# A change to a kernel

A Trainium2 kernel in Tile. Each change is traced through the code before it is run; then its result is given, and at the end why.

## The inputs

From the reference program:

~~~python
D_MODEL = 1024
BATCH = 1
SEQ = 256
DEPTH = 1
A_HEADS = 8
A_HEAD_DIM = 128
IDX_HEADS = 8
IDX_DIM = 64
TOPK_MAX = 256
Q_BLOCK = 128
REL_BUCKETS = 32
REL_MAX_DIST = 128
B_HEADS = 8
B_HEAD_DIM = D_MODEL // B_HEADS
B_CHUNK = 64
C_HEADS = 4
C_QK_DIM = 256
C_V_DIM = 512
C_CHUNK = 128
N_GROUPS = 4
EXPERTS_PER_GROUP = 8
N_EXPERTS = N_GROUPS * EXPERTS_PER_GROUP
EXPERT_TOPK = 2
D_EXPERT = 512
EPS = 1e-6
A_WIDTH = A_HEADS * A_HEAD_DIM
B_WIDTH = B_HEADS * B_HEAD_DIM
C_QK_WIDTH = C_HEADS * C_QK_DIM
C_V_WIDTH = C_HEADS * C_V_DIM
IN_SPLITS = (A_WIDTH, A_WIDTH, A_WIDTH, IDX_HEADS * IDX_DIM, IDX_DIM, IDX_HEADS,
             B_WIDTH, B_WIDTH, B_WIDTH, B_WIDTH,
             C_QK_WIDTH, C_QK_WIDTH, C_V_WIDTH, C_V_WIDTH,
             D_MODEL, D_MODEL, D_MODEL)
N_IN = sum(IN_SPLITS)
DEPTH_2 = 2
N_A = DEPTH_2 // 2
N_B = DEPTH_2 - N_A
D_FF = ((8 * D_MODEL // 3 + 127) // 128) * 128
FFN_RES_SCALE = 0.5
D_A = 2 * D_MODEL
CHUNK = 128
SGU_GROUPS = 8
def setup_inputs(seed=0):
    out = dict(first_inputs(seed))
    for name, value in second_inputs(seed + 1).items():
        if name != "x":
            out[name + "_2"] = value
    return out
def setup_inputs(seed=0):
    import zlib
    import numpy as np
    out = dict(_drawn_inputs(seed))
    spreads = {}
    factors = {'norm2_g': 2.765,
     'hgrn_norm_g': 4.145,
     'router_group_b': 64.0,
     'router_expert_b': 8.0,
     'ffn_norm_2': 3.866,
     'mix_norm_2': 3.916,
     'a_ln_g_2': 33.074,
     'a_ln_b_2': 32.238,
     'a_b_s_2': 4.81,
     'kv_norm_2': 20.349,
     'final_norm_2': 8.328}
    for name, (base, spread) in spreads.items():
        noise = np.random.default_rng([zlib.crc32(name.encode()), seed]).standard_normal(out[name].shape)
        drawn = base * np.exp(spread * noise) if base else spread * noise
        out[name] = jnp.asarray(drawn.astype(out[name].dtype))
    for name, factor in factors.items():
        out[name] = (out[name] * factor).astype(out[name].dtype)
    return out
~~~

## The kernel

This version passes the check below. Parts that the changes do not touch are left out, as marked.

~~~python
import numpy as np
from contextlib import ExitStack, contextmanager
import concourse.bass as bass
import concourse.tile as tile
from concourse import mybir
from concourse.bass import ds
F32 = mybir.dt.float32
F32R = mybir.dt.float32r
I32 = mybir.dt.int32
U8 = mybir.dt.uint8
AF = mybir.ActivationFunctionType
OP = mybir.AluOpType
# ... lines 13 to 16 left out
S = 256
KT = D // 128
NEG = -1.0e38
REPL = -3.4e38
EPS = 1e-6
NE = 32
DE = 512
CAP = 64
DFF = 2816
NF = DFF // 128
AH = 8
BH = 8
# ... lines 29 to 35 stand in the diff
TCK = dict(schedule_with_timeline_sim=True)
def pack_b(w):
    k, n = w.shape
    return w.reshape(k // 128, 128, n // 256, 256).transpose(2, 1, 0, 3).reshape(n // 256, 128, -1)
def pack_a(w):
    k, n = w.shape
    return w.reshape(k // 512, 4, 128, n // 512, 512).transpose(3, 0, 2, 1, 4).reshape(-1, 128, 2048)
def pack_o(w):
    k = w.shape[0]
# ... lines 45 to 47 left out
def constants():
    p = np.arange(128)
    out = {}
    ident = np.eye(128, dtype=np.float32)
    out["ident"] = ident
    out["anti"] = np.ascontiguousarray(ident[::-1])
# ... lines 54 to 57 left out
    for i in range(7):
        c = 1 << i
        m = (s // (2 * c) == t // (2 * c)) & ((s // c) % 2 == 0)
        lev.append(m[:, (p // c) % 2 == 1])
# ... lines 62 to 75 left out
    oh = np.zeros((128, 384), np.float32)
    oh[bucket, np.arange(384)] = 1.0
    out["bucket"] = oh
    sel = np.zeros((128, 136), np.float32)
    sel[:64, :64] = sel[:64, 64:128] = np.eye(64)
    sel[64:72, 128:] = np.eye(8)
    out["sel"] = sel
    out["before"] = (s < t).astype(np.float32)
    out["upto"] = (s <= t).astype(np.float32)
    out["iota"] = np.broadcast_to(np.arange(128, dtype=np.float32), (128, 128)).copy()
# ... lines 86 to 88 left out
CONST_1 = ["cneg", "sel", "dec", "cos", "sin", "bucket"]
CONST_0 = ["ident", "anti"]
CONST_M = ["before", "i2", "iota"]
# ... lines 92 to 95 left out
def pack(inp):
# ... lines 97 to 99 left out
    a["k0"] = cat_consts(CONST_0, cs)
# ... lines 101 to 104 left out
    a["ks"] = cat_consts(CONST_S, cs)
# ... lines 106 to 133 left out
    eg = g("expert_w_gate")[0].reshape(NE, 2, 4, 128, 512).transpose(0, 1, 3, 2, 4).reshape(NE, 2, 128, 2048)
    eu = g("expert_w_up")[0].reshape(NE, 2, 4, 128, 512).transpose(0, 1, 3, 2, 4).reshape(NE, 2, 128, 2048)
    ed = g("expert_w_down")[0].reshape(NE, 4, 128, 2, 512).transpose(0, 3, 2, 1, 4).reshape(NE, 2, 128, 2048)
# ... lines 137 to 143 left out
    a["w_su"] = pack_a(aw[:, :2048])
    a["ln_g"] = g("a_ln_g_2")
    a["ln_b"] = g("a_ln_b_2")
    a["w_s"] = g("a_w_s_2")[0].transpose(2, 0, 1).reshape(128, -1)
    a["b_s"] = g("a_b_s_2")[0].T
    a["w_so"] = pack_o(g("a_w_out_2")[0])
    kv = g("w_kv_2").reshape(8, 128, 512).transpose(1, 0, 2)
    a["w_kv"] = kv.reshape(128, 2, 4 * 512).transpose(1, 0, 2)
    a["w_q"] = pack_b(g("b_w_q_2")[0])
# ... lines 153 to 159 stand in the diff
        self.nhalf = 0
        self.whx = None
        self.res = self.edge = self.rest = None
        self.nfront = FRONT
        self.ready = []
        self.ahead = []
        self.jobs = []
        self.behind = None
        self.steps = iter(())
        self.nunit = 0
    def pad(self, pool, n, name):
        pool.tile([128, n // 4], F32, name=name)
    def dbg(self, name, ap):
        if name in self.dbgs:
            if self.res is not None:
# ... lines 175 to 179 left out
                self.res = self.edge = self.rest = None
            self.nc.sync.dma_start(self.dbgs[name], ap)
    def stage(self, ap, n=2048):
        if self.ahead:
            return self.ahead.pop(0)
        ws = self.stg.tile([128, 2048], F32, name="ws", bufs=WS)
        self.nc.sync.dma_start(ws[:, :n], ap)
        return ws
    def whl(self, shape, dt, last):
        return self.stg.tile(shape, dt, name="whd", bufs=1) if last else self.stg.tile(shape, dt, name="whl", bufs=WHL - 1)
    def load_ahead(self, aps):
        self.ahead = [self.stage(ap) for ap in aps]
# ... lines 192 to 195 left out
    def load_split(self, ap, kt, n=2048):
        nc = self.nc
        ws = self.stage(ap, n)
# ... lines 199 to 203 left out
        parts = []
        for i in range(2):
# ... lines 206 to 212 left out
            src = ws[:, i * m:i * m + m]
# ... lines 214 to 216 left out
            for ins, other in zip((w1, w2), behind or ()):
                if other is not None:
                    self.no_sync(ins, other)
            self.last_split = w1, w2
            parts.append((wh, wl))
# ... lines 222 to 225 left out
        def get(k, c0=0, c1=w):
            o = (k % per) * w
            return tuple(p[:, o + c0:o + c1] for p in parts[k // per])
# ... lines 229 to 235 left out
    def unit_b(self, ap, hi, lo, kt=KT, n=2, mid=None):
        w = self.weights(ap, kt)
        ps = self.psum.tile([128, n, S], F32, name="mm", tag="mm", bufs=4)
        for j in range(n):
            for k in range(kt):
                ins = self.mm3(ps[:, j], *w(k, j * 128, j * 128 + 128), hi[:, k], lo[:, k], k == 0, k == kt - 1)
                if j and k == 0 and mid is not None:
                    self.no_sync(ins, after)
# ... lines 244 to 246 left out
    def mms(self, n=1, tag="mm"):
        ps = [self.psum.tile([128, 512], F32, name=tag, tag=tag, bufs=4) for _ in range(n)]
        return ps if n > 1 else ps[0]
    def block_a(self, aps, hi, lo, mid=None, between=None):
        ps = self.mms(2)
        last = 4 * len(aps) - 1
# ... lines 253 to 266 left out
    def unit_o(self, acc, ap, pairs, first, last, mid=None):
        w = self.weights(ap, 2)
        if last:
            order = [(k, t, h) for t in range(2) for h in range(2) for k in range(2)]
        else:
            order = [(k, t, h) for k in range(2) for t in range(2) for h in range(2)]
        def mms(k, t, h):
            ts = slice(t * 128, t * 128 + 128)
            return self.mm3(acc[t][h], pairs[k][0][:, ts], pairs[k][1][:, ts], *w(k, h * 512, h * 512 + 512), first and k == 0, last and k == 1)
# ... lines 276 to 283 left out
    def evac(self, out, src, scale=None):
# ... lines 285 to 295 left out
    def rms(self, junk, name="rs"):
        nc = self.nc
        ss = self.small.tile([128, 2], F32, name="ss", bufs=2)
        rs = self.small.tile([128, 2], F32, name=name, bufs=2)
        for t in range(2):
            ins = nc.scalar.activation(junk, self.x[:, t], AF.Square, accum_out=ss[:, t:t + 1])
            if self.edge:
                self.chain(self.edge[1], ins)
        self.edge = None
# ... lines 305 to 307 left out
    def rms_twice(self, junk, gain):
        nc, small = self.nc, self.small
        ss = small.tile([128, 2, 2], F32, name="ss2")
        rs = small.tile([128, 2, 2], F32, name="rs2")
        out = small.tile([128, 2], F32, name="rs13")
        for i in range(2):
            for t in range(2):
                ins = nc.scalar.activation(junk, self.x[:, t], AF.Square, accum_out=ss[:, i, t:t + 1])
# ... lines 316 to 318 left out
        self.edge = None
# ... lines 320 to 326 left out
        def scale(after):
            for t in range(2):
                self.no_sync(nc.vector.tensor_scalar(self.x[:, t], self.x[:, t], rs[:, 0, t:t + 1], None, op0=OP.mult), after)
            self.dbg("x2", self.x)
        return out, scale
    def xt_split(self, specs, ahead=()):
        nc = self.nc
        def tile_of(t):
            ts = slice(t * 128, t * 128 + 128)
            edge = self.edge
            if edge and t == 0:
                self.fronts, self.nfront = {}, FRONT
                if ahead:
                    self.ready = [self.weights(ap, kt) for ap, kt in ahead]
                    edge[0].append(self.last_split[1])
                    edge[1].append(self.last_split[0])
# ... lines 343 to 345 left out
            pss = self.mms(2)
            for k in range(KT):
                ins = nc.tensor.transpose(pss[k % 2][:, (k // 2) * 128:(k // 2) * 128 + 128],
                                          self.x[:, t, k * 128:k * 128 + 128], self.ident)
            if edge and t == 0:
                if self.rest:
                    self.no_sync(self.rest(), ins)
                self.rest = None
                self.res(1, 0)
            for gain, hi, lo in specs:
                for k in range(KT):
                    if edge and t == 0 and k == 4:
# ... lines 358 to 360 left out
                    h = nc.scalar.activation(hi[:, k, ts], src, AF.Copy, scale=gain[:, k:k + 1])
                    l = nc.vector.scalar_tensor_tensor(lo[:, k, ts], src, gain[:, k:k + 1], hi[:, k, ts].bitcast(F32),
                                                       op0=OP.mult, op1=OP.subtract)
                    if edge:
                        self.chain(edge[0], l)
                        self.chain(edge[1], h)
                        self.fronts[t] = h, l
        return tile_of
    def t_split(self, src, hi, lo, n, gain=None):
        nc = self.nc
        for i in range(0, n, 2):
            ps = self.mms().rearrange("p (a b) -> p a b", a=2)
            for j in range(2):
                for t in range(2):
                    nc.tensor.transpose(ps[:, j, t * 128:t * 128 + 128], src(i + j, t), self.ident)
            c = slice(i, i + 2)
            if gain is None:
                self.split(hi[:, c], lo[:, c], ps)
            else:
                nc.scalar.activation(hi[:, c], ps, AF.Copy, scale=gain)
                nc.vector.scalar_tensor_tensor(lo[:, c], ps, gain, hi[:, c].bitcast(F32), op0=OP.mult, op1=OP.subtract)
    def row(self, pool, ap, n=1024, name="row", **kw):
        r = pool.tile([128, n], F32, name=name, **kw)
        self.nc.sync.dma_start(r, ap.to_broadcast([128, n]))
        return r
    def run(self):
        tc, nc, d = self.tc, self.nc, self.d
        with ExitStack() as es:
            self.main = es.enter_context(tc.tile_pool(name="main", bufs=1))
            self.small = es.enter_context(tc.tile_pool(name="small", bufs=1))
            self.pad(self.small, PADS[0], "pad0")
            self.stg = es.enter_context(tc.tile_pool(name="stg", bufs=3))
            self.psum = es.enter_context(tc.tile_pool(name="psum", bufs=4, space=PSUM))
            self.dram = es.enter_context(tc.tile_pool(name="scr", bufs=1, space=DRAM))
            main = self.main
            self.cm = main.tile([128, KT], F32, name="cm")
            nc.sync.dma_start(self.cm, d["c"])
            self.x = main.tile([128, 2, 1024], F32, name="x")
            for t in range(2):
                nc.sync.dma_start(self.x[:, t], d["x"][t * 128:t * 128 + 128])
            k0 = main.tile([128, 256], F32, name="k0")
            nc.sync.dma_start(k0, d["k0"])
            self.ident, self.anti = k0[:, :128], k0[:, 128:]
            self.ones = main.tile([128, 128], F32, name="ones")
            nc.vector.memset(self.ones, 1.0)
            self.mhalf = main.tile([128, 32], F32, name="mhalf")
# ... lines 407 to 413 stand in the diff
            eights = ExitStack()
            self.exs = eights.enter_context(tc.tile_pool(name="exs", bufs=1))
            self.slots = [self.exs.tile([128, 2048], F32, name="wp")]
            self.units = [(2 * p + j, u) for p in range(NE // 2) for u in range(6) for j in range(2)]
            self.nload = self.nuse = 0
            self.pad(self.exs, PADS[1], "pad1")
            self.b8p = eights.enter_context(tc.tile_pool(name="b8", bufs=1))
            with tc.tile_pool(name="mix", bufs=1) as self.mix:
                self.hybrid()
# ... lines 423 to 429 stand in the diff
            self.dbg("f0", self.x)
            with tc.tile_pool(name="sgu", bufs=1) as self.sgup:
                self.sgu()
            self.dbg("m0", self.x)
            self.ffn(1)
            self.kvp = es.enter_context(tc.tile_pool(name="kv", bufs=1))
            with tc.tile_pool(name="kvt", bufs=1) as kvt:
                self.ffn(2, between=self.kv(kvt))
            self.dbg("f1", self.x)
            with tc.tile_pool(name="sb", bufs=1) as self.sbp:
                self.stick()
            self.dbg("m1", self.x)
# ... lines 442 to 449 stand in the diff
        ss = self.small.tile([128, 2, 2], F32, name="ssl")
        rs = self.small.tile([128, 2], F32, name="rsl")
        order = []
        def finish(t, h):
            o = self.x[:, t, h * 512:h * 512 + 512]
            self.chain(order, nc.vector.scalar_tensor_tensor(o, o, rs[:, t:t + 1], g[:, h * 512:h * 512 + 512], op0=OP.mult, op1=OP.mult))
            nc.sync.dma_start(self.out[t * 128:t * 128 + 128, h * 512:h * 512 + 512], o)
        for t in range(2):
            if t:
# ... lines 459 to 467 left out
            self.chain(order, nc.vector.scalar_tensor_tensor(b, b, 1.0 / D, a, op0=OP.mult, op1=OP.add))
# ... lines 469 to 471 left out
    def ada_first(self, xt):
        nc = self.nc
        units = {}
        for u in range(4):
            for chunk in (1, 0):
                if u or not chunk:
                    ws = self.b8([128, 2048], name="adaf")
                else:
                    ws = self.mix.tile([128, 2048], F32, name="adw", bufs=1)
                units[u, chunk] = ws
                nc.sync.dma_start(ws, self.d["ada"][chunk * 4 + u])
# ... lines 483 to 488 left out
        def row(u, chunk, n):
            ws, pr = units[u, chunk], self.mms(tag="bg")
            for k in range(n, KT):
                self.chain(pe, nc.tensor.matmul(pr[:1, :256], self.sc[:, k:k + 1], ws[:, k * 256:k * 256 + 256],
# ... lines 493 to 495 left out
        def sums(u, chunk, o, acc=None):
            ps, r = self.mms(tag="bg"), rows.get((u, chunk))
            for j in range(2):
                c = slice(j * 128, j * 128 + 128)
                if acc is not None:
                    self.chain(pe, nc.tensor.matmul(ps[:, j:j + 1], acc[:, c], self.ones[:, 0:1], start=True, stop=r is None))
                if r is not None:
                    self.chain(pe, nc.tensor.matmul(ps[:, j:j + 1], r[:, c], self.ones[:1, 0:1], start=acc is None, stop=True))
            c = slice(2 * u, 2 * u + 2)
            self.chain(dve, nc.vector.tensor_add(o[:, c], ps[:, :2], self.cc[:, 8 + 8 * chunk + 2 * u:10 + 8 * chunk + 2 * u]))
# ... lines 506 to 511 left out
        for u in range(4):
            c = slice(2 * u, 2 * u + 2)
# ... lines 514 to 519 left out
            self.chain(dve, nc.vector.scalar_tensor_tensor(a1[:, c], a1[:, c], 1.0, self.cc[:, c], op0=OP.add, op1=OP.mult))
            hs = []
            for k in (2 * u, 2 * u + 1):
                h = self.small.tile([128, S], F32, name="hn", tag="tmp", bufs=2)
                nc.scalar.activation(h, xt[u][:, k % 2], AF.Identity, bias=sh1[:, k:k + 1], scale=a1[:, k:k + 1])
                nc.scalar.copy(self.hi[:, k], h)
                hs.append(h)
            if u < 3:
                acc = weigh(u + 1)
            for k, h in zip((2 * u, 2 * u + 1), hs):
                self.chain(dve, nc.vector.tensor_sub(self.lo[:, k], h, self.hi[:, k].bitcast(F32)))
    def chain(self, order, ins):
        if order:
            self.no_sync(ins, order[-1])
        order.append(ins)
    def no_sync(self, later, earlier):
        self.tc.add_manual_dep(later.ins, earlier.ins.name,
                               mybir.DependencyInfo(mybir.DependencyClass.NoSync, mybir.DependencyReason.DATA),
                               reason="order")
    def weigh_sum(self, ws, acc, n=KT, order=None):
        for k in range(n):
            w, s = ws[:, k * 256:k * 256 + 256], self.sc[:, k:k + 1]
            if k == 0:
                ins = self.nc.vector.tensor_scalar(acc, w, s, None, op0=OP.mult)
            else:
                ins = self.nc.vector.scalar_tensor_tensor(acc, w, s, acc, op0=OP.mult, op1=OP.add)
# ... lines 546 to 549 left out
        ps = self.mms()
# ... lines 551 to 553 left out
    def ada_jobs(self, chunk, done):
# ... lines 555 to 557 left out
        def step(u):
# ... lines 559 to 563 left out
            ws = self.mix.tile([128, 2048], F32, name="adw", bufs=1)
# ... lines 565 to 570 left out
        ps = self.mms()
# ... lines 572 to 577 left out
    def later_ada(self):
        nc, d = self.nc, self.d
        def scale2(o):
            self.a2c = self.small.tile([128, KT], F32, name="a2c")
# ... lines 582 to 605 left out
    def b8(self, shape, dt=F32, name="b8"):
        return self.b8p.tile(shape, dt, name=name, tag="b8", bufs=NB8)
# ... lines 608 to 610 left out
    def hybrid(self):
        nc, d, mix = self.nc, self.d, self.mix
        hi, lo = self.hi, self.lo
# ... lines 614 to 616 left out
        xn = self.b8([128, 2, 1024], name="xn")
        rs = self.rms(xn[:, 0])
# ... lines 619 to 647 left out
        ps = self.mms()
# ... lines 649 to 651 left out
        ps = self.mms()
        nc.tensor.matmul(ps[:, :S], kk["sel"][:, :128], ikw, start=True, stop=True)
        for t in range(2):
            nc.tensor.matmul(ps[:, S + 8 * t:S + 8 * t + 8], ikw[:, t * 128:t * 128 + 128], kk["sel"][:, 128:], start=True, stop=True)
# ... lines 656 to 658 left out
        sel = [self.select(t, iq, ik, iw) for t in range(2)]
# ... lines 660 to 681 left out
        for _ in self.steps:
# ... lines 683 to 693 left out
        at = self.retention_scores(cqr, ckr)
# ... lines 695 to 715 left out
        s = self.small.tile([128, 512], F32, name="tmp", bufs=2)
# ... lines 717 to 735 left out
        ps = self.psum.tile([128, 512], F32, name="bg", tag="bg", bufs=4)
# ... lines 737 to 741 left out
        self.bias = self.b8([128, AH, S], name="bias")
# ... lines 743 to 802 left out
    def attend(self, pr, av, oa):
        nc, mix = self.nc, self.mix
        for h2 in range(4):
            po = self.mms(tag="bg").rearrange("p (a b) -> p a b", a=2)
            for j in range(2):
# ... lines 808 to 812 left out
                pt = mix.tile([128, 384], F32, name="pt", bufs=2)
# ... lines 814 to 896 left out
    def decay_out(self, att, bi, ob):
# ... lines 898 to 901 left out
        rs = self.small.tile([128, 16], F32, name="rsb")
        pss = []
        for t in range(2):
            for g in range(2):
                ps = self.psum.tile([128, 4, 128], F32, name="bg", tag="bg", bufs=4)
                pss.append(ps)
                for j in range(4):
                    h = 4 * g + j
                    hc = slice(h * 128, h * 128 + 128)
# ... lines 911 to 921 left out
        for t in range(2):
            for g in range(2):
                for j in range(4):
                    h = 4 * g + j
                    hc = slice(h * 128, h * 128 + 128)
# ... lines 927 to 929 left out
        self.t_split(lambda c, t: ob[:, t, c * 128:c * 128 + 128], out[0], out[1], BH, gain=self.cc[:, 128:129])
        self.dbg("obh", out[0].bitcast(F32))
        self.dbg("obl", out[1].bitcast(F32))
        return out
    def rotate(self, a):
        nc = self.nc
        cos = self.kk["cos"][:, None, :].to_broadcast([128, CH, S])
        sin = self.kk["sin"][:, None, :].to_broadcast([128, CH, S])
        e, o = a[:, :, 0], a[:, :, 1]
        tmp = self.b8([128, 2, CH, S], name="rot")
        nc.vector.tensor_mul(tmp[:, 0], o, sin)
        nc.vector.tensor_mul(tmp[:, 1], e, sin)
        nc.vector.tensor_mul(e, e, cos)
        nc.vector.tensor_sub(e, e, tmp[:, 0])
        nc.vector.tensor_mul(o, o, cos)
        nc.vector.tensor_add(o, o, tmp[:, 1])
        return a
    def retention_scores(self, q, k):
        nc = self.nc
        dec = self.kk["dec"].rearrange("p (h t) -> p h t", h=CH)
        at = self.b8([128, CH, 384], name="attc")
        for h in range(CH):
# ... lines 952 to 956 left out
            nc.vector.tensor_mul(at[:, h, :256], ps[:, :256], dec[:, h])
            nc.vector.tensor_mul(at[:, h, 256:], ps[:, 256:], dec[:, h, :128])
        return at
    def retention(self, at, v, oc):
        nc = self.nc
        out = [(self.b8([128, 8, S], F32R, name="och"), self.b8([128, 8, S], F32R, name="ocl")) for _ in range(2)]
        for t in range(2):
# ... lines 964 to 966 left out
            for h in range(CH):
                hc = slice(h * 512, h * 512 + 512)
                ps = self.psum.tile([128, 512], F32, name="bg", tag="bg", bufs=4)
                pss.append(ps)
                if t == 0:
                    nc.tensor.matmul(ps, at[:, h, :128], v[0][:, hc], start=True, stop=True)
                else:
                    nc.tensor.matmul(ps, at[:, h, 128:256], v[0][:, hc], start=True, stop=False)
                    nc.tensor.matmul(ps, at[:, h, 256:], v[1][:, hc], start=False, stop=True)
# ... lines 976 to 979 left out
            for h in range(CH):
                hc = slice(h * 512, h * 512 + 512)
                nc.vector.scalar_tensor_tensor(oc[t][:, hc], pss[h], rs[:, h:h + 1], oc[t][:, hc], op0=OP.mult, op1=OP.mult)
        for z in range(2):
            self.t_split(lambda c, t: oc[t][:, (8 * z + c) * 128:(8 * z + c) * 128 + 128], out[z][0], out[z][1], 8)
        self.dbg("och0", out[0][0].bitcast(F32))
        self.dbg("och1", out[1][0].bitcast(F32))
        return Cat(out[0][0], out[1][0]), Cat(out[0][1], out[1][1])
    def experts(self):
# ... lines 989 to 999 stand in the diff
            rank, topi, gates = self.route(km)
# ... lines 1001 to 1034 stand in the diff
        if self.nload < len(self.units):
# ... lines 1036 to 1060 stand in the diff
        if pend is not None:
# ... lines 1062 to 1076 stand in the diff
            V.tensor_copy(gs[j * 64:j * 64 + 64], po[j * 64:j * 64 + 64, 256 + j:257 + j])
        nc.scalar.copy(ot, po[:, :S])
        ahead()
# ... lines 1080 to 1096 stand in the diff
        before, iota = km[:, :128], km[:, 192:320]
        while self.nload < NSLOT:
            self.load_slot()
        def sm(n, name):
            return small.tile([128, 2, n], F32, name=name)
        ones = self.exs.tile([128, 128], F32R, name="ones_r")
        nc.gpsimd.tensor_copy(ones, self.ones)
        earlier = self.exs.tile([128, 128], F32R, name="before_r")
        nc.gpsimd.tensor_copy(earlier, before)
        pm, two = small.tile([128, 4], F32, name="pm"), sm(8, "two")
        nc.gpsimd.tensor_scalar(pm, iota[:, :4], -100.0, None, op0=OP.add)
        nc.gpsimd.memset(two, -NEG)
# ... lines 1109 to 1114 stand in the diff
        def turn(t, q):
            for k in range(4 * q, 4 * q + 4):
                ins = nc.tensor.transpose(pss[t][q][:, (k % 4) * 128:(k % 4) * 128 + 128], self.x[:, t, k * 128:k * 128 + 128], self.ident)
            return ins
        def evac(t, q):
            c = xT[:, t, 4 * q:4 * q + 4].rearrange("p a b -> p (a b)")
            if q and t:
                self.chain(edge[0], V.tensor_copy(c, pss[t][q]))
            else:
                self.chain(edge[1], nc.scalar.copy(c, pss[t][q]))
        def square(t, h):
            self.chain(edge[1], nc.scalar.activation(junk, self.x[:, t, h * 512:h * 512 + 512], AF.Square, accum_out=ss[:, t, h:h + 1]))
        def logits(t):
# ... lines 1128 to 1130 left out
            V.tensor_scalar(ss[:, t, 0:1], ss[:, t, 0:1], 1.0 / D, EPS, op0=OP.mult, op1=OP.add)
            V.scalar_tensor_tensor(ss[:, t, 1:2], ss[:, t, 1:2], 1.0 / D, ss[:, t, 0:1], op0=OP.mult, op1=OP.add)
            ins = nc.gpsimd.tensor_tensor(out=rs[:, t:t + 1], in0=ss[:, t, 1:2], in1=self.mhalf[:, :1], op=OP.pow)
            V.scalar_tensor_tensor(lg[:, t], pl, rs[:, t:t + 1], self.base, op0=OP.mult, op1=OP.add)
            return ins
        turn(0, 0)
        self.no_sync(self.rest(), turn(0, 1))
        self.res(1, 0)
        square(0, 0)
        square(0, 1)
        evac(0, 0)
        evac(0, 1)
        turn(1, 0)
# ... lines 1144 to 1157 stand in the diff
        V.tensor_reduce(gm, lg[:, :, :4], axis=AX.X, op=OP.max)
        V.tensor_tensor(og, lg[:, :, :4], gm.to_broadcast([128, 2, 4]), op=OP.is_equal)
        V.tensor_mul(og, og, pm[:, None].to_broadcast([128, 2, 4]))
        V.tensor_reduce(gi, og, axis=AX.X, op=OP.min)
        V.tensor_tensor(og, pm[:, None].to_broadcast([128, 2, 4]), gi.to_broadcast([128, 2, 4]), op=OP.is_equal)
        og4 = og[:, :, :, None].to_broadcast([128, 2, 4, 8])
        ig, m8, rp, ssel = sm(8, "ig"), sm(8, "m8r"), sm(8, "rp"), sm(8, "ssel")
        ip = small.tile([128, 2, 4, 8], F32, name="ip")
        V.tensor_mul(ip, lg[:, :, 4:].rearrange("p a (g e) -> p a g e", g=4), og4)
        V.tensor_reduce(ig, ip.rearrange("p a g e -> p a e g"), axis=AX.X, op=OP.add)
        for t in range(2):
            V.max(out=m8[:, t], in_=ig[:, t])
        V.tensor_copy(two[:, :, :2], m8[:, :, :2])
        for t in range(2):
# ... lines 1172 to 1178 stand in the diff
        pt = self.mms()[:, :NE]
        for t in range(2):
            nc.tensor.matmul(pt, ones, sel[:, t], start=(t == 0), stop=(t == 1))
        rank = small.tile([128, 2, NE], F32, name="rank")
        V.tensor_scalar(rank, sel.bitcast(F32), -1000.0, 1000.0, op0=OP.mult, op1=OP.add)
        V.tensor_add(rank, rank, pk)
        top = small.tile([128, 1], F32, name="top")
        topi = small.tile([1, 1], I32, name="topi")
        V.tensor_reduce(top, pt, axis=AX.X, op=OP.max)
        V.tensor_copy(topi, top[0:1])
        self.dbg("rank", rank)
        def gates():
            ws, den = sm(8, "wsel"), sm(1, "den")
            gate = small.tile([128, 2, NE], F32, name="gate")
            V.tensor_sub(ge, lg[:, :, :4], gm.to_broadcast([128, 2, 4]))
            nc.scalar.activation(ge, ge, AF.Exp)
            V.tensor_sub(ws, ig, m8[:, :, 0:1].to_broadcast([128, 2, 8]))
            nc.scalar.activation(ws, ws, AF.Exp)
            V.tensor_mul(ws, ws, ssel)
            V.tensor_reduce(den, ws, axis=AX.X, op=OP.add)
            V.tensor_reduce(gs, ge, axis=AX.X, op=OP.add)
            V.tensor_mul(den, den, gs)
            V.reciprocal(den, den)
            V.tensor_mul(ws, ws, den.to_broadcast([128, 2, 8]))
            V.tensor_mul(gate.rearrange("p a (g e) -> p a g e", g=4), og4, ws[:, :, None, :].to_broadcast([128, 2, 4, 8]))
            self.dbg("gate", gate)
            rgs = small.tile([128, NE, 4], F32, name="rgs")
            nc.gpsimd.tensor_copy(rgs[:, :, 0:2], rank.rearrange("p a e -> p e a"))
            nc.gpsimd.tensor_copy(rgs[:, :, 2:4], gate.rearrange("p a e -> p e a"))
            return gate, rgs
        return rank, topi, gates
    def overflow(self, topi, rgs, iota):
        nc, d, tc, exs = self.nc, self.d, self.tc, self.exs
        C = self.cap_limit
        n = nc.values_load(topi[0:1, 0:1], min_val=0, max_val=S)
        rg = self.dram.tile([NE, 128, 4], F32, name="rgscr")
        def mm():
            return self.psum.tile([128, 512], F32, name="mm", tag="mm", bufs=4)
        with tc.If(n > C):
            nc.sync.dma_start(rg.rearrange("e p c -> p e c"), rgs)
            with tc.For_i(0, NE) as e:
                with tc.tile_pool(name="ov", bufs=1) as ov:
# ... lines 1221 to 1226 left out
                    for c0 in range(C, S, 128):
                        oh, ot = [self.exw.tile([128, S], F32, name="ot", bufs=2).rearrange("p (t s) -> p t s", t=2)
                                  for _ in range(2)]
                        rc = ov.tile([128, 2], F32, name="rc")
                        nc.vector.tensor_scalar(rc, r[:, 0:2], float(-c0), None, op0=OP.add)
                        for t in range(2):
                            nc.vector.tensor_scalar(oh[:, t], iota, rc[:, t:t + 1], None, op0=OP.is_equal)
                        ps = mm()
                        for t in range(2):
                            nc.tensor.transpose(ps[:, t * 128:t * 128 + 128], oh[:, t], self.ident)
                        for t in range(2):
                            nc.tensor.matmul(ps[:, 256:257], oh[:, t], r[:, 2 + t:3 + t], start=(t == 0), stop=(t == 1))
                        nc.vector.tensor_copy(ot, ps[:, :256].rearrange("p (t s) -> p t s", t=2))
                        gs = ov.tile([128, 1], F32, name="ogs")
                        nc.vector.tensor_copy(gs, ps[:, 256:257])
# ... lines 1242 to 1254 stand in the diff
                        for ft in range(4):
                            nc.tensor.transpose(ps[:, ft * 128:ft * 128 + 128], s[:, ft * 128:ft * 128 + 128], self.ident)
                        nc.vector.tensor_copy(at, ps)
                        for h in range(2):
                            c = slice(h * 512, h * 512 + 512)
                            ps = mm()
                            for ft in range(4):
                                nc.tensor.matmul(ps, at[:, ft * 128:ft * 128 + 128], weight(4 + h, ft * 512),
                                                 start=(ft == 0), stop=(ft == 3))
                            dn = exs.tile([128, 512], F32, name="odn", tag="act")
                            nc.vector.scalar_tensor_tensor(dn, ps, gs, self.gt2[:, c], op0=OP.mult, op1=OP.mult)
                            for t in range(2):
                                ps = mm()
                                nc.tensor.matmul(ps, ot[:, t], dn, start=True, stop=True)
                                nc.vector.tensor_add(self.x[:, t, c], self.x[:, t, c], ps)
    def ffn(self, i, final=None, between=iter(())):
        nc, d = self.nc, self.d
        n = NF // 2
        with self.tc.tile_pool(name="ffn", bufs=1) as fp:
            gain = self.cc[:, 64 + 8 * i:72 + 8 * i]
            if final is not None:
                both = self.small.tile([128, KT], F32, name="gg")
                nc.vector.tensor_mul(both, gain, self.cc[:, 56:64])
                gain = both
            xt = self.xt_split([(gain, self.hi, self.lo)], [(d["w_fi"][i, z], KT) for z in range(2 if final is None else 1)])
            xt(0)
            if final is not None:
                self.behind, self.nfront = self.fronts[0], FRONT
                self.ready.append(self.load_split(d["w_fi"][i, 1], KT))
                self.behind, self.nfront = None, 0
            pairs = {}
            def pair(u):
                ah = fp.tile([128, 2, S], F32R, name="fh", bufs=3)
                al = fp.tile([128, 2, S], F32R, name="fl", bufs=3)
                pairs[u] = [(ah[:, j], al[:, j]) for j in range(2)]
                return ah, al
            a = fp.tile([128, 2, S], F32, name="fa")
            ps = self.mms(2)
            for z in range(2):
                w = self.weights(d["w_fi"][i, z], KT)
                for t in range(2):
                    ts = slice(t * 128, t * 128 + 128)
                    for k in range(KT):
                        self.mm3(ps[t][:, z * S:z * S + S], self.hi[:, k, ts], self.lo[:, k, ts], *w(k), k == 0, k == KT - 1)
                    if z == t == 0:
                        xt(1)
            junk = fp.tile([128, 1024], F32, name="xn")
            if final is None:
                rs = self.rms(junk)
            else:
                rs, scale = self.rms_twice(junk, final)
            self.rs = rs
            for t in range(2):
                s = fp.tile([128, S], F32, name="fs", bufs=2)
                nc.scalar.activation(s, ps[t][:, :S], AF.Silu, scale=rs[:, t:t + 1])
                ins = nc.vector.scalar_tensor_tensor(a[:, t], ps[t][:, S:], rs[:, t:t + 1], s, op0=OP.mult, op1=OP.mult)
            acc = self.acc4()
            for u in range(1, n):
                g, v = fp.tile([128, 2, S], F32, name="fg", bufs=2), fp.tile([128, 2, S], F32, name="fu", bufs=2)
                pg = self.unit_b(d["w_fi"][i, 2 * u], self.hi, self.lo)
# ... lines 1315 to 1319 left out
                if u == 1 and final is None:
                    self.t_split(lambda c, t: a[:, t, c * 128:c * 128 + 128], *pair(0), 2)
                pv = self.unit_b(d["w_fi"][i, 2 * u + 1], self.hi, self.lo)
                if u == 1 and final is not None:
# ... lines 1324 to 1326 left out
                    self.t_split(lambda c, t: a[:, t, c * 128:c * 128 + 128], *pair(0), 2)
                    scale(ins)
                nc.vector.tensor_mul(v, pv, row)
                nc.vector.tensor_mul(v, v, g)
                self.split(*pair(u), v)
# ... lines 1332 to 1335 left out
    def token_row(self, pool, rs, after):
        nc = self.nc
        dg = pool.tile([128, 2, 128], F32, name="rdiag")
        for t in range(2):
            nc.vector.tensor_scalar(dg[:, t], self.ident, rs[:, t:t + 1], None, op0=OP.mult)
        ps = self.mms()[:, :S]
        self.no_sync(nc.tensor.matmul(ps, self.ones, dg, start=True, stop=True), after)
        row = pool.tile([128, S], F32, name="rrow")
        nc.scalar.copy(row, ps)
        return row[:, None, :].to_broadcast([128, 2, S])
    def residual(self, acc, scale):
        nc = self.nc
        self.edge = [], []
        def res(t, h):
            c = slice(h * 512, h * 512 + 512)
            x = self.x[:, t, c]
            if isinstance(scale, float):
                ins = nc.vector.scalar_tensor_tensor(x, acc[t][h], scale, x, op0=OP.mult, op1=OP.add)
            else:
                tmp = self.small.tile([128, 512], F32, name="tmp", bufs=2)
                self.chain(self.edge[0], nc.vector.tensor_mul(tmp, acc[t][h], scale[:, c]))
                ins = nc.vector.tensor_add(x, x, tmp)
# ... lines 1358 to 1360 left out
        nc, d, sp, small = self.nc, self.d, self.sgup, self.small
# ... lines 1362 to 1387 left out
        rs = small.tile([128, 2], F32, name="lnr")
# ... lines 1389 to 1450 left out
        ps = self.block_a([d["w_kv"][0], d["w_kv"][1]], kh, kl)
        kv = kt.tile([128, 2, 2, 512], F32, name="kvx")
        rs = self.rs
# ... lines 1454 to 1471 left out
    def stick(self):
# ... lines 1473 to 1487 left out
        rs = self.rms(sp.tile([128, 1024], F32, name="xn"))
# ... lines 1489 to 1497 left out
        def first():
            before = self.last_mm
            ps = self.mms().rearrange("p (a b) -> p a b", a=2)
            for j in range(2):
                for t in range(2):
                    ins = nc.tensor.transpose(ps[:, j, t * 128:t * 128 + 128], q0[:, t, j * 128:j * 128 + 128], self.ident)
# ... lines 1504 to 1514 left out
                be = sp.tile([128, 4 * S], F32, name="be", bufs=4)
# ... lines 1516 to 1535 left out
        def values(g):
            oh = sp.tile([128, 2, S], F32R, name="oh", bufs=2)
            ol = sp.tile([128, 2, S], F32R, name="ol", bufs=2)
            pts = []
            for j in range(4):
                pt = self.mms()
# ... lines 1542 to 1546 left out
                ptt = sp.tile([128, 384], F32, name="pt", bufs=4)
# ... lines 1548 to 1553 left out
            po = self.mms().rearrange("p (a b) -> p a b", a=2)
            for i in range(2):
                for z in range(2):
                    pt = pts[2 * i + z]
# ... lines 1558 to 1573 left out
class Cat:
    def __init__(self, a, b):
        self.t = (a, b)
# ... lines 1577 to 1579 left out
def build(arrays, out_ap, nc, dbg=None, **kw):
    aps = {n: nc.dram_tensor("in_" + n, v.shape, mybir.dt.from_np(v.dtype), kind="ExternalInput").ap() for n, v in arrays.items()}
# ... lines 1582 to 1592 left out
~~~

## The check

Each version is built for the chip and then run in the instruction-level simulator with its race detector on. The run must end, and the outputs must be finite and agree with the reference within bounds. A version can fail by a data race, a semaphore race, a deadlock, NaN or inf, wrong values, a read of memory that it has not written, or a refusal by the build. The simulator fills memory that was never written with NaN and refuses most reads of bytes that still belong to an earlier tile. Tile gives a tile its slot at its first write; tiles of one tag take their slots in the order in which the code first writes them, while other ready work may be reordered; a deadlock over slots is found when the kernel is built.

## Change 1, to the kernel above

~~~diff
--- before.py
+++ after.py
@@ -29,7 +29,7 @@
 CH = 4
 NB8 = 9
 WS, WHL, WH2 = 3, 3, 3
-NE_B8, NE_MIX, NSLOT = 8, 4, 19
+NE_B8, NE_MIX, NSLOT = 7, 4, 17
 ADA_EVERY, ADA_FROM = 3, 6
 FRONT = 4
 PADS = 320, 128, 128, 224
@@ -153,7 +153,7 @@
     a["w_o"] = pack_o(g("b_w_o_2")[0])
     return {k: np.ascontiguousarray(v) for k, v in a.items()}
 class Program:
-    def __init__(self, tc, d, out, dbg=None, cap_limit=CAP):
+    def __init__(self, tc, d, out, dbg=None, cap_limit=8):
         self.tc, self.nc, self.d, self.out, self.dbgs = tc, tc.nc, d, out, dbg or {}
         self.cap_limit = cap_limit
         self.flip = 0
@@ -407,7 +407,7 @@
             nc.vector.memset(self.mhalf, -0.5)
             self.cc = main.tile([128, d["cols"].shape[1]], F32, name="cc")
             nc.sync.dma_start(self.cc, d["cols"])
-            self.parts()
+            self.hi, self.lo = [main.tile([128, KT, S], F32R, name=n) for n in ("hi", "lo")]
             self.modscr = self.dram.tile([6, 1024], F32, name="modscr")
             self.rowp = es.enter_context(tc.tile_pool(name="rowp", bufs=1))
             self.km = self.rowp.tile([128, 320], F32, name="km")
@@ -423,7 +423,6 @@
             fg = self.row(self.rowp, d["rows"][0:1], name="fg", tag="row", bufs=2)
             self.experts()
             eights.close()
-            self.parts()
             self.whx = es.enter_context(tc.tile_pool(name="whx", bufs=1))
             self.pad(self.whx, PADS[2], "pad2")
             self.ffn(0, fg)
@@ -442,8 +441,6 @@
             g = self.row(self.rowp, d["rows"][1:2], name="fing", tag="row", bufs=2)
             self.ffn(3)
             self.last_norm(g)
-    def parts(self):
-        self.hi, self.lo = [self.main.tile([128, KT, S], F32R, name=n, tag="hl", bufs=2) for n in ("hi", "lo")]
     def last_norm(self, g):
         nc = self.nc
         junk = self.small.tile([128, 512], F32, name="sqj", bufs=1)
@@ -989,11 +986,10 @@
         nc, tc, d, V = self.nc, self.tc, self.d, self.nc.vector
         km, C, exs = self.km, self.cap_limit, self.exs
         iota = km[:, 192:320]
-        self.xn, spare = [self.main.tile([128, 2, 1024], F32, name=n, tag="hl", bufs=2) for n in ("xnr", "wr")]
         with tc.tile_pool(name="exw", bufs=1) as self.exw:
-            self.slots.append(spare.rearrange("p a c -> p (a c)"))
+            self.pe = []
             self.slots += [self.b8([128, 2048], name="we") for _ in range(NE_B8)]
-            xgs = self.b8([128, 2, KT, 2, CAP], name="xg")
+            xgs = [self.b8([128, KT, 4, CAP], name="xg") for _ in range(2)]
             self.slots += [self.exw.tile([128, 2048], F32, name="wx", bufs=NE_MIX) for _ in range(NE_MIX)]
             self.slots += [self.stg.tile([128, 2048], F32, name="ws", bufs=WS) for _ in range(WS)]
             self.slots += [self.whl([128, 2048], F32, False) for _ in range(WHL - 1)]
@@ -1001,34 +997,39 @@
             self.dhl = self.whl([128, 2, 2, 512], F32R, True)
             yp = self.acc4()
             ohs = {}
-            def places(p):
-                e2 = slice(2 * p, 2 * p + 2)
-                ohs[p] = oh = exs.tile([128, 2, 2, CAP], F32, name="oh", bufs=2)
-                V.tensor_tensor(oh, iota[:, None, None, :CAP].to_broadcast([128, 2, 2, CAP]),
-                                rank[:, :, e2, None].to_broadcast([128, 2, 2, CAP]), op=OP.is_equal)
+            def places(q):
+                e4 = slice(4 * q, 4 * q + 4)
+                ohs[q] = oh = exs.tile([128, 2, 4, CAP], F32R, name="oh", bufs=2)
+                V.tensor_tensor(oh, iota[:, None, None, :CAP].to_broadcast([128, 2, 4, CAP]),
+                                rank[:, :, e4, None].to_broadcast([128, 2, 4, CAP]), op=OP.is_equal)
                 if C < CAP:
-                    V.memset(oh[..., C:], 0.0)
-            def gather(p):
-                oh, xg = ohs[p], xgs[:, p % 2]
-                for k0 in range(0, KT, 4):
-                    ps = self.mms().rearrange("p (k a c) -> p k a c", k=4, a=2)
-                    for k in range(k0, k0 + 4):
-                        for t in range(2):
-                            nc.tensor.matmul(ps[:, k - k0], self.xn[:, t, k * 128:k * 128 + 128], oh[:, t], start=(t == 0), stop=(t == 1))
-                        gain, shift = self.a2c[:, k:k + 1], self.sh2c[:, k:k + 1]
-                        nc.scalar.activation(xg[:, k], ps[:, k - k0], AF.Identity, bias=shift, scale=gain)
+                    V.memset(oh[..., C:].bitcast(F32), 0.0)
+            def gather(q, ks):
+                oh, xg = ohs[q], xgs[q % 2]
+                parts = [(hz, t) for t in range(2) for hz in (self.hl, self.hh)]
+                for k in ks:
+                    if k % 2 == 0:
+                        both = self.mms().rearrange("p (k a c) -> p k a c", k=2, a=4)
+                    ps = both[:, k % 2]
+                    for i, (hz, t) in enumerate(parts):
+                        self.chain(self.pe, nc.tensor.matmul(ps, hz[:, t, k * 128:k * 128 + 128], oh[:, t], start=(i == 0), stop=(i == 3)))
+                    gain, shift = self.a2c[:, k:k + 1], self.sh2c[:, k:k + 1]
+                    nc.scalar.activation(xg[:, k], ps, AF.Identity, bias=shift, scale=gain)
             places(0)
             gate, rgs = gates()
-            gather(0)
+            gather(0, range(4))
             pend = None
             for p in range(NE // 2):
+                q, ks = p // 2 + 1, range(4 * (p % 2), 4 * (p % 2) + 4)
                 def ahead():
-                    if p + 1 < NE // 2:
-                        places(p + 1)
-                        gather(p + 1)
-                pend = self.pair(p, xgs[:, p % 2], ohs[p], gate, yp, pend, ahead)
+                    if 4 * q < NE:
+                        if p % 2 == 0:
+                            places(q)
+                        gather(q, ks)
+                pend = self.pair(p, xgs[p // 2 % 2], ohs[p // 2], gate, yp, pend, ahead, gather)
                 if p == 0:
                     self.overflow(topi, rgs, iota)
+                    self.pe = []
             self.spread(*pend)
             self.residual(yp, self.gt2)
     def load_slot(self):
@@ -1036,25 +1037,26 @@
             ins = self.nc.sync.dma_start(self.slots[self.nload % NSLOT], self.d["w_e"][self.units[self.nload]])
             self.nload += 1
             return ins
-    def both(self, outs, xs, ks, w, order):
+    def both(self, ps, xs, ks, last):
         ws = [self.slots[(self.nuse + j) % NSLOT] for j in range(2)]
         self.nuse += 2
         for k in ks:
-            for ps, c in outs:
-                for j in range(2):
-                    ins = self.nc.tensor.matmul(ps[j * 64:j * 64 + 64], xs(k)[j], w(ws[j], k, c), start=(k == 0), stop=(k == order[1]))
-                    self.chain(order[0], ins)
+            for j in range(2):
+                o = k % 4 * 512
+                self.chain(self.pe, self.nc.tensor.matmul(ps[j * 64:j * 64 + 64], xs[:, k, j], ws[j][:, o:o + 512],
+                                                          start=(k == 0), stop=(k == last)))
         for _ in range(2):
             self.load_slot()
-    def pair(self, p, xg, oh, gate, yp, pend, ahead):
-        nc, exs, V = self.nc, self.exs, self.nc.vector
-        e0, order = 2 * p, []
+    def pair(self, p, xg, oh, gate, yp, pend, ahead, gather):
+        nc, exs, V, pe = self.nc, self.exs, self.nc.vector, self.pe
+        j0, e0 = 2 * p % 4, 2 * p
         ps = []
         for z in range(2):
             ps.append(self.mms())
             for u in range(2):
-                self.both([(ps[z], 0)], lambda k: [xg[:, k, j] for j in range(2)], range(4 * u, 4 * u + 4),
-                          lambda w, k, c: w[:, k % 4 * 512:k % 4 * 512 + 512], (order, KT - 1))
+                self.both(ps[z], xg[:, :, j0:j0 + 2], range(4 * u, 4 * u + 4), KT - 1)
+                if p == 0 and z == 0 and u == 0:
+                    gather(0, range(4, KT))
         a = exs.tile([128, 512], F32, name="act")
         nc.scalar.activation(a, ps[0], AF.Silu)
         V.tensor_mul(a, a, ps[1])
@@ -1062,15 +1064,15 @@
             self.spread(*pend)
         pt = self.mms()
         for ft in range(4):
-            nc.tensor.transpose(pt[:, ft * 128:ft * 128 + 128], a[:, ft * 128:ft * 128 + 128], self.ident)
-        at = exs.tile([128, 4, 2, CAP], F32, name="actT")
+            self.chain(pe, nc.tensor.transpose(pt[:, ft * 128:ft * 128 + 128], a[:, ft * 128:ft * 128 + 128], self.ident))
+        at = self.small.tile([128, 4, 2, CAP], F32, name="actT", tag="tmp", bufs=2)
         nc.scalar.copy(at.rearrange("p a b c -> p (a b c)"), pt)
         po = self.mms()
-        o2 = [oh[:, t].rearrange("p a c -> p (a c)") for t in range(2)]
-        for t in range(2):
-            nc.tensor.transpose(po[:, t * 128:t * 128 + 128], o2[t], self.ident)
-        for t in range(2):
-            nc.tensor.matmul(po[:, 256:258], o2[t], gate[:, t, e0:e0 + 2], start=(t == 0), stop=(t == 1))
+        o2 = [oh[:, t, j0:j0 + 2].rearrange("p a c -> p (a c)").bitcast(F32) for t in range(2)]
+        for t in range(2):
+            self.chain(pe, nc.tensor.transpose(po[:, t * 128:t * 128 + 128], o2[t], self.ident))
+        for t in range(2):
+            self.chain(pe, nc.tensor.matmul(po[:, 256:258], o2[t], gate[:, t, e0:e0 + 2], start=(t == 0), stop=(t == 1)))
         ot = self.exw.tile([128, S], F32R, name="ot", bufs=2)
         gs = self.small.tile([128, 1], F32, name="gsl", bufs=2)
         for j in range(2):
@@ -1080,17 +1082,16 @@
         dh, dl = self.dhl[:, 0], self.dhl[:, 1]
         for h in range(2):
             pd = self.mms()
-            self.both([(pd, 0)], lambda k: [at[:, k, j] for j in range(2)], range(4),
-                      lambda w, k, c: w[:, k * 512:k * 512 + 512], (order, 3))
+            self.both(pd, at, range(4), 3)
             nc.scalar.activation(dh[:, h], pd, AF.Copy, scale=gs)
             V.scalar_tensor_tensor(dl[:, h], pd, gs, dh[:, h].bitcast(F32), op0=OP.mult, op1=OP.subtract)
         return p, dh, dl, ot, yp
     def spread(self, p, dh, dl, ot, yp):
         for h in range(2):
             for t in range(2):
-                o = ot[:, t * 128:t * 128 + 128]
-                self.nc.tensor.matmul(yp[t][h], o, dl[:, h], start=(p == 0), stop=False)
-                self.nc.tensor.matmul(yp[t][h], o, dh[:, h], start=False, stop=(p == NE // 2 - 1))
+                for i, part in enumerate((dl, dh)):
+                    self.chain(self.pe, self.nc.tensor.matmul(yp[t][h], ot[:, t * 128:t * 128 + 128], part[:, h],
+                                                              start=(p == 0 and i == 0), stop=(p == NE // 2 - 1 and i == 1)))
     def route(self, km):
         nc, d, small = self.nc, self.d, self.small
         V, edge = nc.vector, self.edge
@@ -1109,6 +1110,8 @@
         junk = self.exs.tile([128, 512], F32, name="act")
         xT = self.whl([128, 2, KT, 128], F32, True)
         ss, rs, lg = sm(2, "ssr"), small.tile([128, 2], F32, name="rsr"), sm(36, "lg")
+        hh = self.hh = self.hi.rearrange("p (a k) t -> p a (k t)", a=2)
+        hl = self.hl = self.lo.rearrange("p (a k) t -> p a (k t)", a=2)
         for h in range(2):
             self.res(0, h)
         pss = [self.mms(2) for _ in range(2)]
@@ -1144,14 +1147,15 @@
         square(1, 0)
         self.res(1, 1)
         logits(0)
-        self.chain(edge[1], nc.scalar.activation(self.xn[:, 0], self.x[:, 0], AF.Copy, scale=rs[:, 0:1]))
+        self.chain(edge[1], nc.scalar.activation(hh[:, 0], self.x[:, 0], AF.Copy, scale=rs[:, 0:1]))
+        self.chain(edge[0], V.scalar_tensor_tensor(hl[:, 0], self.x[:, 0], rs[:, 0:1], hh[:, 0].bitcast(F32), op0=OP.mult, op1=OP.subtract))
         evac(1, 0)
         turn(1, 1)
         evac(1, 1)
         square(1, 1)
         logits(1)
         self.chain(edge[1], nc.scalar.activation(junk[:, :1], self.ones[:, :1], AF.Exp))
-        self.chain(edge[1], nc.scalar.activation(self.xn[:, 1], self.x[:, 1], AF.Copy, scale=rs[:, 1:2]))
+        self.chain(edge[1], nc.scalar.activation(hh[:, 1], self.x[:, 1], AF.Copy, scale=rs[:, 1:2]))
         self.res = self.rest = self.edge = None
         self.dbg("x1", self.x)
         gm, ge, gs, gi, og = sm(1, "gm"), sm(4, "ge"), sm(1, "gs"), sm(1, "gi"), sm(4, "og")
@@ -1172,7 +1176,8 @@
             V.match_replace(out=rp[:, t], in_to_replace=two[:, t], in_values=ig[:, t], imm_value=REPL)
         V.tensor_tensor(ssel, rp, ig, op=OP.not_equal)
         sel = small.tile([128, 2, NE], F32R, name="sel")
-        V.tensor_mul(sel.rearrange("p a (g e) -> p a g e", g=4), og4, ssel[:, :, None, :].to_broadcast([128, 2, 4, 8]))
+        found = V.tensor_mul(sel.rearrange("p a (g e) -> p a g e", g=4), og4, ssel[:, :, None, :].to_broadcast([128, 2, 4, 8]))
+        self.no_sync(V.scalar_tensor_tensor(hl[:, 1], self.x[:, 1], rs[:, 1:2], hh[:, 1].bitcast(F32), op0=OP.mult, op1=OP.subtract), found)
         pk = self.mms()[:, :2 * NE].rearrange("p (a b) -> p a b", a=2)
         nc.tensor.matmul(pk, earlier, sel, start=True, stop=False)
         nc.tensor.matmul(pk[:, 1], ones, sel[:, 0], start=False, stop=True)
@@ -1242,13 +1247,16 @@
                         pz = [mm() for _ in range(2)]
                         for k in range(KT):
                             ps = mm()[:, :128]
-                            for t in range(2):
-                                nc.tensor.matmul(ps, self.xn[:, t, k * 128:k * 128 + 128], oh[:, t], start=(t == 0), stop=(t == 1))
+                            parts = [(hz, t) for hz in (self.hh, self.hl) for t in range(2)]
+                            for i, (hz, t) in enumerate(parts):
+                                nc.tensor.matmul(ps, hz[:, t, k * 128:k * 128 + 128].bitcast(F32), oh[:, t],
+                                                 start=(i == 0), stop=(i == 3))
                             xg = ov.tile([128, 128], F32, name="oxg", bufs=2)
                             nc.scalar.activation(xg, ps, AF.Identity, bias=self.sh2c[:, k:k + 1], scale=self.a2c[:, k:k + 1])
                             for z in range(2):
                                 nc.tensor.matmul(pz[z], xg, weight(2 * z + k // 4, k % 4 * 512), start=(k == 0), stop=(k == KT - 1))
-                        s, at = [exs.tile([128, 512], F32, name=n) for n in ("act", "actT")]
+                        s = exs.tile([128, 512], F32, name="act")
+                        at = self.small.tile([128, 512], F32, name="actT", tag="tmp", bufs=2)
                         nc.scalar.activation(s, pz[0], AF.Silu)
                         nc.vector.tensor_mul(s, s, pz[1])
                         ps = mm()
~~~

### Trace

1. The hunks, in order.
 - Constants: NE_B8 8→7, NSLOT 19→17.
 - `cap_limit` default CAP→8.
 - hi/lo become fixed `main` tiles. `parts()` and both of its calls go, and so does tag "hl".
 - `experts`: the spare slot and `xn` go. `xgs` becomes two b8 tiles. `oh` is F32R over four experts, and gather takes a k range. `self.pe` is a PE chain, reset after `overflow`.
 - `both`/`pair`: all matmuls and transposes join `self.pe`. `at` moves from `exs` to `small` tag "tmp".
 - `spread`: its matmuls join `self.pe`.
 - `route`: writes `hh`/`hl`, views of hi/lo, as a split of the normalised x.
 - `overflow`: gathers from hh and hl as F32, and `at` comes from "tmp".

2. Slot count. The list holds wp 1 + b8 7 + wx 4 + ws 3 + whl 2 = 17 = NSLOT. For tag b8, 7 weights + 2 xg = 9 = NB8. `both` run by hand: the first call uses slots 0,1 and loads units 17,18 into slots 0,1. The ninth uses 16 and 0, and loads 33,34 into 33%17=16 and 0. There are 16 pairs × 6 calls × 2 = 192 uses, against 32·6 = 192 units. This agrees.

3. Space. hi/lo are 8*256*4 = 8192 B each, as the two "hl" buffers were. An xg tile is 8*4*64*4 = 8192 B, one b8 buffer. `oh` grows from 1024 to 2048 B in two buffers, +2048 B in `exs`. `actT` leaves `exs`, −2048 B. "tmp" is already 512 fp32 wide and two deep. No growth.

4. Gather indices. For p=0, q=1, ks=0..3, and places(1) runs. For p=1, q=1, ks=4..7. For p=2 the pair uses `xgs[1]` and `ohs[1]`, both finished. p=14 has q=8 and 4q=32, so nothing more is gathered. Pair 0 starts with only k 0..3 of xg[0]; `gather(0, range(4, KT))` comes after u=0 and before u=1 reads k 4..7. Every xg byte is written before its read. With j0 = 2p%4 (0,2,0,2), the experts 4(p//2)+j0 equal 2p. Right.

5. Is PSUM accumulation in gather sound? A bank holds two k groups of 256 columns. The k=1 group's start clears the bits of the whole bank, but group k=0 is already complete and its data stay, as the Trainium skill's PSUM page says of `first_mm`. ACT reading k=0 beside PE writing k=1 in one bank is a same-bank pair, which Tile serialises. In `both`, j=0 and j=1 write partitions 0-63 and 64-127, so their starts clear different quadrants. In `spread`, start is on the dl matmul of p=0 and stop on dh of p=15. Sound.

6. Are hh/hl written before they are read? hh[:,0], hl[:,0] and hh[:,1] are written in `route`, and hl[:,1] after `found`, all ahead of `gather(0, ...)`. The split is hi plus remainder, and the four parts sum both. The view `(a k) t -> a (k t)` gives [128,2,1024]. Earlier readers of hi/lo touch the same tile objects, so access tracking orders them.

7. C=8. `V.memset(oh[..., C:].bitcast(F32), 0.0)` zeroes ranks 8..63. Overflow blocks start at 8 and 136, which covers 8..255. Zeroed columns give zero rows of ot. The arithmetic is complete. Whether the builder objects to an F32 memset into a tile that an F32R matmul reads is not settled by the printed lines. The overflow block is built whatever the load.

8. Buffers across `overflow`. Tag "ot" of `exw` has bufs=2. Pair 0 writes one: `ot = self.exw.tile([128, S], F32R, name="ot", bufs=2)`. It is not read in pair 0; it goes into `pend`, and its readers are the `spread` matmuls issued inside pair 1. `overflow` then takes two of the same tag: `oh, ot = [self.exw.tile([128, S], F32, name="ot", bufs=2)...`. Both are live together: oh is read by the gather matmuls, while ot is written by `tensor_copy(ot, ...)` before them. That makes three tiles over two slots, unless pair 0's spread runs ahead of the If block.

9. How did the earlier code resolve that? Its `spread` was plain `self.nc.tensor.matmul(yp[t][h], ...)`. Inputs were pair 0's ot and dhl, outputs the four accumulators, and no chain applied. Nothing in it needs overflow or pair 1. As ready work it may be scheduled before the If block, freeing pair 0's ot.

10. Is it still free? Now each spread matmul is `self.chain(self.pe, ...)`. `self.pe = []` after overflow cuts only the link back to pair 0. In pair 1 the fresh list first receives `self.both(ps[z], ...)`, 4 calls × 8 = 32 matmuls, and only then `self.spread(*pend)`. The spread is held behind the matmuls into pair 1's `ps[0]` and `ps[1]`.

11. Can those 32 matmuls go ahead of the If block? `ps[0]` is a `self.mms()` tile of tag "mm". Overflow's `mm()` takes the same tag from the same pool, earlier in the code. Tiles of one tag are first written in code order, so pair 1's ps[0] cannot get its bank until overflow's mm tiles have been written. The If is scheduled as one unit, so those tiles come only when the whole block does.

12. The cycle: the overflow block needs a second "ot" slot; the slot needs pair 0's ot released; the release needs pair 1's spread; the spread follows pair 1's `both` in the chain; `both` needs "mm" tiles that come after overflow's. Each link is a scheduling edge or a slot allocation, so the build meets it.

13. Could other printed lines break the cycle? The one chain reset comes before pair 1, not between `both` and `spread`. Lines 1221 to 1226 are left out and could alter little about an "ot" tile allocated in printed lines. Pairs 1 to 15 have no If between them: pair p's new ot is written after spread(p−1) in code, and two slots suffice.

14. "tmp" holding `actT`: pair 0's `at` is read by its own `both` before overflow, so its slot frees. For "act", pair 0's `a` is last read by its transposes. No hold there.

15. Weighing. Slots, indices, the split and the accumulation flags all hold. The chained spread closes a loop through the "ot" slots and the "mm" order around the overflow block, on every schedule and at build. The memset view is a lesser, unsettled risk. The forecast is a deadlock over slots; doubt remains over how the builder treats NoSync edges and tag order around the If.

Verdict before the run: it deadlocks (chance of passing: 32 in 100).

### Result

The version deadlocked.

~~~text
DeadlockException: Deadlock detected!
Tile ws_7547 (needed by I-7548, InstDMACopy from kernel.py::186) is waiting for a slot of tag 'ws' (without tag= or offset=, a tile's tag is its name) of pool 'stg' (bufs=3); all of that tag's slots are held by ws_5092, ws_5093, ws_5094.
Tile fing_15054 (needed by I-15055, InstDMACopy from kernel.py::384) is waiting for a slot of tag 'row' of pool 'rowp' (bufs=2); all of that tag's slots are held by fg_5074, row5_4060.
Tile oh_5988 (needed by I-5989, InstTensorTensor from kernel.py::1003) is waiting for a slot of tag 'oh' (without tag= or offset=, a tile's tag is its name) of pool 'exs' (bufs=2); all of that tag's slots are held by oh_5244, oh_5370.
Tile ot_5455 (needed by I-5436, BassTileConditionalBlock from kernel.py::1222) is waiting for a slot of tag 'ot' (without tag= or offset=, a tile's tag is its name) of pool 'exw' (bufs=2); only 1 of that tag's slots is held (by ot_5365), but this control-flow block can't start until as many are free as its body uses.
If the tiles on a line above must be live at the same time, raise bufs= for their tag or give some of them another tag.
  line 1598, in kernel: build(arrays, out, nc)
  line 1590, in build: with tile.TileContext(nc, **TCK) as tc:
~~~

## Trying a fix

Steps 8 to 12 found it: the message's `ot_5365` is pair 0's tile, and I-5436 is the overflow block, which needs both "ot" slots. Pair 0's chained `spread` must therefore stand ahead of `overflow`. `oh_5988`, `ws_7547` and `fing_15054` wait downstream.

~~~diff
--- before.py
+++ after.py
@@ -1029,4 +1029,6 @@
                 pend = self.pair(p, xgs[p // 2 % 2], ohs[p // 2], gate, yp, pend, ahead, gather)
                 if p == 0:
+                    self.spread(*pend)
+                    pend = None
                     self.overflow(topi, rgs, iota)
                     self.pe = []
~~~

Pair 0's `spread` now follows only pair 0's own matmuls, so its "ot" slot is released before the block. Pair 1 receives None and skips `spread`; every later pair and the accumulation flags of p = 0 and 15 stay as they were. No bytes are added. The risk is a second fault hidden behind the first, in the left-out overflow loads or the split values, which weighs less than the closed cycle. Chance of passing: 77 in 100.

The patched version passed the check.

The run confirms that releasing pair 0's slot ahead of the block ends the deadlock; the patched version was not run on a chip. The patch cures the fault; pair 0's `spread` no longer stands behind pair 1's `both`, while the `spread` of each of pairs 1 to 14 still stands behind the next pair's `both`. "follows only pair 0's own matmuls" is false: `ahead()` has also put the matmuls of `gather(1, ks)` on `self.pe`. "must" is too strong: leaving pair 0's `spread` unchained is another place to mend, untested.

## Why change 1 failed

As the message puts it, this control-flow block can't start until as many slots of tag "ot" are free as its body uses. Here the body uses both "ot" slots, so every reader of pair 0's `ot` has to be able to run before the block. Before the change, the plain `nc.tensor.matmul` calls of `spread` carried no chain and could go ahead of it. That pair 1's "mm" tiles wait for those of the block stays likely: no message names that tag.

On a chip. The build stops while the instructions are being ordered, so no program exists and nothing reaches a chip.

The trace in hindsight. The forecast of a deadlock was right. Steps 8 to 12 decided it, and the patched version, in which the slot is released first, passed; the "mm" link of step 11 was not tested alone. Step 13 passes over left-out lines with "could alter little", which is a guess. The doubt of step 7 about the F32 memset into an F32R tile is settled by the patched version, which keeps that line and passed.

To carry over. When instructions that were free to move are put on an ordering chain, check which tile slots their inputs hold, and whether a control-flow block between the write and those instructions needs the same tag's slots before it can start.
